# A change to a kernel

A Trainium2 kernel in raw Bass. Each change is traced through the code before it is run; then its result is given, and at the end why.

## The inputs

From the reference program:

~~~python
D_MODEL = 1024
BATCH = 1
SEQ = 512
DEPTH = 2
CHUNK = 64
HEAD_DIM = 64
GROUP_WIDTH = D_MODEL // 4
N_HEADS = GROUP_WIDTH // HEAD_DIM
ROPE_THETA = 10000.0
NEG_INF = -1e30
A_PREV_CHUNKS = 8
REL_CLIP = 128
MLA_NOPE_DIM = HEAD_DIM
MLA_ROPE_DIM = HEAD_DIM // 2
MLA_V_DIM = HEAD_DIM
MLA_Q_RANK = 192
MLA_KV_RANK = 128
Q_BLOCK = 128
SWA_WINDOW = 128
SWA_PREV_CHUNKS = SWA_WINDOW // CHUNK
SWA_KV_HEADS = 2
MEM_LEN = 256
MEM_HEADS = 4
SPLIT_WIDTHS = (
    GROUP_WIDTH, GROUP_WIDTH, GROUP_WIDTH, GROUP_WIDTH,
    MLA_Q_RANK, MLA_KV_RANK, MLA_ROPE_DIM, GROUP_WIDTH,
    GROUP_WIDTH, SWA_KV_HEADS * HEAD_DIM, SWA_KV_HEADS * HEAD_DIM, GROUP_WIDTH,
    GROUP_WIDTH, GROUP_WIDTH,
)
PROJ_WIDTH = sum(SPLIT_WIDTHS)
MIX_WIDTH = D_MODEL
FOURIER_WIDTH = MIX_WIDTH // 2
N_HEADS_2 = (MIX_WIDTH - FOURIER_WIDTH) // HEAD_DIM
N_KV_HEADS = 2
KV_GROUP = N_HEADS_2 // N_KV_HEADS
WINDOW = 128
BLOCK = 128
D_FF = 2816
CONV_WIDTH = 3
EPS = 1e-6
def setup_inputs(seed=0):
    out = dict(first_inputs(seed))
    for name, value in second_inputs(seed + 1).items():
        if name != "x":
            out[name + "_2"] = value
    return out
def setup_inputs(seed=0):
    import zlib
    import numpy as np
    out = dict(_drawn_inputs(seed))
    spreads = {}
    factors = {'rel_bias': 5.623,
     'mla_q_norm': 8.0,
     'w_uq': 2.736,
     'mla_kv_norm': 8.0,
     'swa_sinks': 8.0,
     'norm1_2': 3.302,
     'b_fourier_2': 3.193,
     'q_norm_2': 7.105,
     'k_norm_2': 7.786,
     'sink_2': 8.0,
     'g_fourier_out_2': 6.106,
     'g_attn_out_2': 5.27,
     'norm2_2': 5.481,
     'conv_b_2': 5.363}
    for name, (base, spread) in spreads.items():
        noise = np.random.default_rng([zlib.crc32(name.encode()), seed]).standard_normal(out[name].shape)
        drawn = base * np.exp(spread * noise) if base else spread * noise
        out[name] = __import__('jax').numpy.asarray(drawn.astype(out[name].dtype))
    for name, factor in factors.items():
        out[name] = (out[name] * factor).astype(out[name].dtype)
    return out
~~~

## The kernel

This version passes the check below. Parts that the changes do not touch are left out, as marked.

~~~python
from contextlib import ExitStack
import numpy as np
import concourse.bass as bass
from concourse import mybir
ALU = mybir.AluOpType
ACT = mybir.ActivationFunctionType
AX = mybir.AxisListType
F32 = mybir.dt.float32
F32R = mybir.dt.float32r
I32 = mybir.dt.int32
P = 128
DEPTH = 2
TOK = 512
DM = 1024
KD = DM // P
# ... lines 16 to 22 left out
SLOT = 2 * 2 * 516
PITCH = SLOT + 48
LINES = 256
W_PHASE = 192
FOLDED = 256
SIN_COLS, EDGE_ROW = 2 * SEQF, 2 * SEQF + 2 * FOLDED
FOLD_COLS = 2 * TOK
UP_WIDTH = 2 * KD * P
HALF_SLOT = KD * P
ALPHA = (2.0 * DEPTH) ** 0.25
NEG = -1e30
RING = 4
# ... lines 35 to 38 left out
def mem_chunk(l, half):
    return 2 * half + 1 if l == 0 else l * B1_CHUNKS + half
def b1_chunk(l, k):
    return 2 * k if l == 0 and k < 2 else l * B1_CHUNKS + 2 + k
def b2_chunk(l, k):
    return B2_FIRST + l * B2_CHUNKS + k
def segments():
# ... lines 46 to 49 left out
    for l in range(DEPTH):
        if l:
            row = b2_chunk(0, 12) + 12 * (l - 1)
# ... lines 53 to 55 left out
            segs.append((b2_chunk(l, 8), 4, SLOT, "mixed", row + 8, True, PIECES))
        c = b2_chunk(l, 12)
        for n, (f0, nf) in enumerate(HALVES):
# ... lines 59 to 61 left out
            segs.append((c + early, nf - early, UP_WIDTH, "up", l * FT + f0 + early, True, 1))
            segs.append((c + nf, KD, nf * P, f"down{n}", l * KD, True, 1))
            c += nf + KD
    return segs
W_IN_TILES = ["aq0", "aq1", "ak0", "ak1", "av0", "av1", "ag0", "ag1", "mq0", "mq1", "mg0", "mg1",
              "bkv", "bq0", "bq1", "ck", "cq0", "cq1", "cv", None, None, None, "cg0", "cg1", "bg0", "bg1"]
# ... lines 68 to 73 stand in the diff
        units += [[], [("u", l, n % TT, n // TT)]]
    units += [[], [("A", l, 1, 0)]] + [[("A", l, cs, i)] for cs, i in ((0, 0), (1, 1), (0, 1))]
    units += [[("pq", l, n)] for n in range(5)]
    for o in range(4):
        units += [[("yP", l, o)], [("yQ", l, o)]]
    units += [[("y_ms", l)]]
# ... lines 80 to 98 left out
def ring_plan():
    plan, uses, at, places = {}, [0] * 8, [0], [0]
    def take(*names, banks=range(RING)):
        for name in names:
            b = banks[at[0] % len(banks)]
            take_on(b, name)
            at[0] += 1
    def take_on(b, name):
        plan[name] = (places[0], b, uses[b])
        places[0] += 1
        uses[b] += 1
    def pair_bank(it):
        return (2, 4)[it["n"] // 2 % 2] + it["par"]
    def interleave(pairs, units, block):
        n, left = 0, list(units)
        for t in range(len(pairs) + 2):
# ... lines 115 to 123 left out
            for _ in range(units_in_step(block, pairs, t)):
                for name in left.pop(0) if left else []:
                    take_on(n % 2, name)
                    n += 1
        assert not left
    for l in range(DEPTH):
        for s in range(2):
            take(*[("w", l, t) for t in W_IN_TILES[2 * s:2 * s + 2]])
            if l == 0:
                take(*[(("mk", "mv")[s], l, t) for t in range(2)])
        take(*[("w", l, t) for t in W_IN_TILES[4:AHEAD]], )
        for b in range(2):
# ... lines 136 to 145 stand in the diff
        if l == 0:
            take(("q", l, 2))
        take_on(5, ("inv_bc", 2 * l))
        if l:
            take(("q", l, 2))
        take(("q", l, 3), ("k", l), ("v", l))
        for b, name in ((2 + l, ("hms", l)), (0, ("u", l, 0, 0)), (3 - l, ("tv2", l)), (5, ("hmt", l)), (1, ("u", l, 1, 0)), (4, ("k_bc", l))):
            take_on(b, name)
        interleave(pairs_block2(l), fourier_units(l), 2)
        for b, name in ((2, ("yf_bc", l)), (3, ("ya_ms", l)), (4, ("ya_bc", l))):
            take_on(b, name)
# ... lines 157 to 168 left out
def vector_columns():
    cols, at = {}, 0
    def add(name, n):
        nonlocal at
        cols[name] = (at, n)
# ... lines 174 to 219 left out
def build(nc, dram, out):
# ... lines 221 to 223 left out
    with ctx:
# ... lines 225 to 234 left out
        w_hi = place("w_hi", [P, 2, PITCH], F32R, phase=W_PHASE)
# ... lines 236 to 238 left out
        w_lo = place("w_lo", [P, 2, PITCH], F32R, phase=W_PHASE)
        at[0] -= 4 * (PITCH - SLOT)
        xt = place("xt", [P, KD, TOK], F32)
        xh = place("xh", [P, KD, TOK], F32R, phase=0)
        xl = place("xl", [P, KD, TOK], F32R)
# ... lines 244 to 246 left out
        tmp = place("tmp", [P, 4, TOK], F32)
        pos_i = place("pos_i", [P, TOK], I32, at[0] - 4 * TOK * 4)
        ident = place("ident", [P, P], F32)
        ones = place("ones", [P, 1], F32)
# ... lines 251 to 263 left out
        stat = place("stat", [P, 8], F32)
        rtok = place("rtok", [P, 8], F32)
# ... lines 266 to 306 left out
        def V(name, k=0, n=1, rows=slice(0, P)):
            c0 = vec_cols[name][0] + k
            return vec[rows, c0:c0 + n]
        banks = [ctx.enter_context(nc.psum_tensor(f"ring{i}", [P, 512], F32)) for i in range(RING)]
# ... lines 311 to 314 left out
        def S(name):
            if name not in sems:
                sems[name] = ctx.enter_context(nc.semaphore(name))
            return sems[name]
# ... lines 319 to 331 left out
        def bank(name):
            return banks[ring[name][1]]
        def wait_full(eng, name, i=None, per=0):
            v = ring[name][0] + 1
            eng.wait_ge(S("ring_full"), v if i is None else i * per + v)
        def freed(name):
            return S(f"ring_freed{ring[name][1]}")
        def wait_taken(eng, name, i=None, per=0):
            v = ring[name][2] + 1
            eng.wait_ge(freed(name), v if i is None else i * per + v)
# ... lines 342 to 345 left out
        def q_of(it, sub):
            b, t, lo = it["branch"], it["pair"], 64 * it["par"]
            cols = slice(sub["qt"] * P, sub["qt"] * P + P)
# ... lines 349 to 351 left out
        def k_of(it, sub):
            b, t, lo, cols = it["branch"], it["pair"], 64 * it["par"], slice(sub["k0"] * P, (sub["k0"] + sub["nb"]) * P)
# ... lines 354 to 387 left out
        def _(sp):
            def swap_halves(dst, src, rows, half, name):
                for first in range(rows.start, rows.stop, 2 * half):
                    for a, b in ((first, first + half), (first + half, first)):
                        sp.dma_start(dst[a:a + half], src[b:b + half]).then_inc(S(name), 16)
# ... lines 393 to 418 left out
            def load(slot, chunk, row, use, width, kind, reuse, by_act, pieces):
                if reuse:
                    sp.wait_ge(S("w_split"), chunk(-1))
                sp.dma_start(w_stage[:, slot, 0:width], dram[kind][row]).then_inc(S(f"w_landed{slot}"), 16)
# ... lines 423 to 438 left out
        def _(pool):
            pool.wait_ge(S("one_row_set"), 1)
            def split(slot, chunk, row, use, width, kind, reuse, by_act, pieces):
                if not by_act:
                    pool.wait_ge(S(f"w_landed{slot}"), use(0) * 16 + 16)
                    if reuse:
                        pool.wait_ge(S("w_used"), chunk(-1))
                    for n in range(pieces):
                        cols = slice(n * width // pieces, (n + 1) * width // pieces)
# ... lines 448 to 453 left out
                if by_act == "fold":
                    source, width = w_fold, 2 * FOLD_COLS
                    pool.wait_ge(S(f"w_landed{slot}"), use(0) * 16 + 16)
                    for n in range(pieces):
                        first = n % (pieces // 2) * 2 * FOLD_COLS // pieces
                        cols = slice(first, first + 2 * FOLD_COLS // pieces)
                        mirrored = slice(FOLD_COLS + first, FOLD_COLS + first + 2 * FOLD_COLS // pieces)
                        ins = nc.gpsimd.tensor_tensor(w_fold[:, mirrored if 2 * n >= pieces else cols], w_stage[:, slot, cols],
                                                      w_stage[:, slot, mirrored], ALU.subtract if 2 * n >= pieces else ALU.add)
                    ins.then_inc(S("w_folded"), 1)
# ... lines 464 to 471 stand in the diff
                    if pieces == 2 and n == 0:
                        ins.then_inc(S("half_split"), 1)
                ins.then_inc(S("w_split"), 1)
            stream_loop(pool, split)
        @block.tensor
        def _(pe):
            used = [False]
            def begin_chunk(c, by_halves=False):
                if by_halves:
                    pe.wait_ge(S("half_split"), c)
                else:
                    pe.wait_ge(S("w_split"), c + 1)
                used[0] = not isinstance(c, int) or c >= 1
            def mm(o, lhs, rhs, start, stop, last=False):
                ins = nc.tensor.matmul(o, lhs, rhs, start=start, stop=stop, skip_group_check=True)
                if last:
                    ins.then_inc(S("ring_full"), 1)
                elif used[0]:
                    ins.then_inc(S("w_used"), 1)
                    used[0] = False
                return ins
            def r3(o, lh, ll, rh, rl, start, stop, last=False):
                mm(o, ll, rh, start, False)
                mm(o, lh, rl, False, False)
                mm(o, lh, rh, False, stop, last)
            def acquire(name, i=None, per=0):
                v = ring[name][2]
                if v > 0:
                    pe.wait_ge(freed(name), v if i is None else i * per + v)
                return bank(name)
            def wtile(arr, slot, k, t):
                return arr[:, slot, k * 256 + t * P:k * 256 + t * P + P]
# ... lines 504 to 518 left out
            def attention(pairs, l, block, between):
                N = len(pairs)
                for t in range(N + 2):
# ... lines 522 to 532 left out
                    if t >= 2:
# ... lines 534 to 543 left out
                        for n, sub in enumerate(it["subs"]):
                            cols = slice(sub["qt"] * P, sub["qt"] * P + P)
# ... lines 546 to 552 left out
                    if 1 <= t <= N:
                        for it in pairs[t - 1]:
# ... lines 555 to 558 left out
                            ins.then_inc(S("ring_full"), 1)
# ... lines 560 to 591 left out
            def mean(name, col, tiles, ready, first=True, last=True):
                o = acquire(name) if first else bank(name)
                for k, x in enumerate(tiles):
                    ready(k)
                    rows = x.shape[0]
                    for t in range(TT):
                        ins = nc.tensor.matmul(o[:, col + t:col + t + 1], x[:, t * P:t * P + P], ones[0:rows, 0:1],
                                               start=(first and k == 0 and t == 0), stop=(k == len(tiles) - 1), skip_group_check=True)
                if last:
                    ins.then_inc(S("ring_full"), 1)
            def spread(name, r, col):
                o = acquire(name)
                for t in range(TT):
                    ins = nc.tensor.transpose(o[:, t * P:t * P + P], r[:, col + t:col + t + 1].to_broadcast([P, P]), ident[:, :])
                ins.then_inc(S("ring_full"), 1)
            def after(name, first):
                return lambda k: pe.wait_ge(S(name), first + k + 1)
# ... lines 609 to 682 left out
            def fourier(l, c0):
# ... lines 684 to 734 left out
                for ot in range(4):
# ... lines 736 to 743 left out
                    for k in range(2):
                        w = slice(FOLD_COLS + k * TOK + ot * P, FOLD_COLS + k * TOK + ot * P + P)
                        r3(o[:, 0:SEQF], w_hi[:, c % 2, w], w_lo[:, c % 2, w], pq_h[:, k, :], pq_l[:, k, :], k == 0, k == 1, k == 1)
# ... lines 747 to 749 left out
                mean(("y_ms", l), 0, [y_squares[0], y_squares[3]], lambda k: None)
                yield
                yield
                mean(("ya_ms", l), 0, ya_squares[0:1], after("ya_sum", 2 * l + 1), last=False)
                yield
            def memory(l, half, t):
# ... lines 756 to 761 stand in the diff
                        pe.wait_ge(S("mem_split"), KD * l + k + 1)
                    if half == 0:
                        r3(o[:, 0:MEM], wtile(w_hi, c % 2, k, t), wtile(w_lo, c % 2, k, t), mem_h[:, k, :], mem_l[:, k, :],
                           k == 0, k == KD - 1, k == KD - 1)
                    else:
                        r3(o[:, 0:MEM], mem_h[:, k, t * P:t * P + P], mem_l[:, k, t * P:t * P + P],
                           w_hi[:, c % 2, k * 256:k * 256 + 256], w_lo[:, c % 2, k * 256:k * 256 + 256],
                           k == 0, k == KD - 1, k == KD - 1)
            for l in range(DEPTH):
                for s in range(2):
                    c = b1_chunk(l, s)
# ... lines 773 to 777 left out
                    if l == 0:
                        for t in range(2):
                            memory(l, s, t)
                c0 = b1_chunk(l, 2) - 2
                with pe.Fori(0, AHEAD // 4 - 1) as i:
                    for s in range(2, 4):
                        begin_chunk(i * 2 + (c0 + s), by_halves=l == 0)
                        for t in range(2):
                            proj(("w", l, W_IN_TILES[2 * s + t]), (c0 + s) % 2, t, i, 1, other_half=i * 2 + (c0 + s) if l + t == 0 else None)
                pe.wait_ge(S("const_loaded"), 16 * 4)
# ... lines 788 to 823 stand in the diff
                    pe.wait_ge(S("norm_inv"), 2 * l + 1)
                    spread(("inv_bc", 2 * l), rtok, 0)
                def mean_square():
                    mean(("ms", 2 * l), 0, [g[:, 0, :]], after("sq_sum", (KD - 1) * (2 * l + 1) - 1))
                begin_chunk(c0)
                if l == 0:
                    used[0] = False
                    o = [acquire(("q", l, t)) for t in range(2)]
# ... lines 832 to 856 left out
                ins.then_inc(S("ring_full"), 1)
                def head_columns():
# ... lines 859 to 862 left out
                    ins.then_inc(S("ring_full"), 1)
# ... lines 864 to 870 left out
                ins.then_inc(S("ring_full"), 1)
# ... lines 872 to 880 left out
                ins.then_inc(S("ring_full"), 1)
# ... lines 882 to 885 left out
                for n in range(KD // 2):
# ... lines 887 to 889 left out
                    for k, t in [(k, t) for k in range(KD) for t in range(2)] if n == 0 else [(k, t) for t in range(2) for k in range(KD)]:
                        if n == 0 and t == 0:
                            pe.wait_ge(S("mix_split"), KD * (DEPTH + l) + k + 1)
# ... lines 893 to 931 left out
        def _(act):
# ... lines 933 to 940 left out
            def round_chunk(c, width=SLOT, half=None, folded=None):
                first, last = (0, width) if half is None else (half * width // 2, (half + 1) * width // 2)
                source = w_stage[:, c % 2, :] if folded is None else w_fold
                if half != 1:
                    if folded is None:
                        act.wait_ge(S(f"w_landed{c % 2}"), c // 2 * 16 + 16)
                    else:
                        act.wait_ge(S("w_folded"), folded + 1)
                    if c >= 2:
                        act.wait_ge(S("w_used"), c - 1)
                ins = A(w_hi[:, c % 2, first:last], source[:, first:last], ACT.Copy)
                if half != 0:
                    ins.then_inc(S("w_hi_done"), 1)
# ... lines 954 to 967 left out
            def take_memory(l, half, t):
                name = (("mk", "mv")[half], l, t)
                wait_full(act, name)
                A((km, vm)[half][:, t, :], bank(name)[:, 0:MEM], ACT.Copy).then_inc(freed(name), 1)
# ... lines 972 to 976 left out
            def attention(pairs, l, block, take_sums, after_out, between):
                N = len(pairs)
                for t in range(N + 4):
# ... lines 980 to 986 left out
                    if t < N:
                        for it in pairs[t]:
# ... lines 989 to 992 left out
                            for sub in it["subs"]:
                                cols = slice(sub["off"], sub["off"] + sub["nb"] * P)
                                ins = A(probs[:, n % 3, cols], bank(("S", n))[:, cols], ACT.Exp, bias=per_row(neg_max, it, sub),
                                        scale=1.0 if it["branch"] == "M" else -1.0, accum_out=per_row(row_sum, it, sub))
# ... lines 997 to 1008 left out
            def evac(name, dst, func=ACT.Copy, rows=slice(0, P), cols=slice(0, TOK), **kw):
                wait_full(act, name)
                A(dst, bank(name)[rows, cols], func, **kw).then_inc(freed(name), 1)
            for l in range(DEPTH):
# ... lines 1013 to 1043 left out
                def token_major(name, dst):
                    wait_full(act, name)
                    A(dst, bank(name)[:, :].rearrange("p (j c) -> p j c", j=TT), ACT.Copy).then_inc(freed(name), 1)
                for t in range(2):
                    token_major(("tv", l, f"av{t}"), va[:, :, t * P:t * P + P])
                def later_projections():
# ... lines 1050 to 1058 left out
                    for n, k, name, rows, sq_rows in ((3, 2, "bkv", P, P), (7, 0, "bq0", P, P), (11, 1, "bq1", 96, 64)):
# ... lines 1060 to 1064 left out
                        A(tmp[0:sq_rows, k, :], bank(w(name))[0:sq_rows, :], ACT.Square).then_inc(freed(w(name)), 1)
# ... lines 1066 to 1112 left out
                    for t in range(2):
                        yield from until(53 + 8 * t)
                        evac(w(f"bg{t}"), g[:, 2 + t, :], ACT.Silu)
# ... lines 1116 to 1119 left out
                ahead = l + 1 < DEPTH
                if ahead:
                    load(mem_f[:, :, :], dram["mem"], "mem_loaded")
                    load_bias(l + 1)
                round_chunk(b1_chunk(l, 14))
                round_chunk(b1_chunk(l, 15))
# ... lines 1126 to 1160 stand in the diff
                        A(g[:, k, :], xt[:, k, :], ACT.Square).then_inc(S("norm_sq"), 1)
            for l in range(DEPTH):
                def norm_std(name, n=4, scale=1.0):
                    wait_full(act, name)
                    A(stat[:, 0:n], bank(name)[:, 0:n], ACT.Sqrt, bias=V("eps6"), scale=scale).then_inc(freed(name), 1)
                norm_std(("ms", 2 * l))
                for t in range(5):
                    name = ("q", l, t) if t < 4 else ("k", l)
                    wait_full(act, name)
                    A(head_sq(t), bank(name)[:, :], ACT.Square).then_inc(S("head_sq"), 1)
# ... lines 1171 to 1175 left out
                A(head_inv[:, 4, :, :], head_inv[:, 4, :, :], ACT.Sqrt, bias=V("eps6")).then_inc(S("head_std"), 1)
                name = ("tv2", l)
                wait_full(act, name)
                A(v2[:, :, :], bank(name)[:, :].rearrange("p (j c) -> p j c", j=TT), ACT.Copy).then_inc(freed(name), 1)
                def u_side(n):
                    name = ("u", l, n % TT, n // TT)
                    wait_full(act, name)
                    A(eo[:, n % 2, 0, :], bank(name)[:, P:2 * P], ACT.Copy, scale=rtok[:, n % TT:n % TT + 1]).then_inc(S("u_side"), 1)
# ... lines 1184 to 1191 left out
                def fourier():
# ... lines 1193 to 1217 left out
                    def square(ot):
                        wait_taken(act, ("yQ", l, ot))
                        A(y_squares[ot], g[:, ot, :], ACT.Square).then_inc(S("y_sq"), 1)
                    for ot in range(4):
                        name = ("yP", l, ot)
                        wait_full(act, name)
                        A(yp[:, ot % 2, :], bank(name)[:, 0:SEQF], ACT.Identity, bias=V(("bf", l), ot)).then_inc(freed(name), 1)
# ... lines 1225 to 1236 left out
                def square_pair(it):
                    k = it["tile"]
                    act.wait_ge(S("out_taken"), it["o"] + 1)
                    A(ya_squares[k], g[:, 4 + k, :], ACT.Square).then_inc(S("ya_sq"), 1)
# ... lines 1241 to 1243 left out
                for k in range(KD):
                    act.wait_ge(S("mix_normed"), KD * l + k + 1)
                    A(mix_h[:, k, :], g[:, k, :], ACT.Copy).then_inc(S("mix_hi"), 1)
                    if k == 1:
                        wait_full(act, ("ya_ms", l))
                        A(stat[:, 4:8], bank(("ya_ms", l))[:, 0:4], ACT.Sqrt, bias=V("eps6"), scale=2.0).then_inc(freed(("ya_ms", l)), 1)
                    if k in (1, 2):
                        round_chunk(b2_chunk(l, 9), half=k - 1)
                def prepare_norm(names, gain, gl, k):
                    wait_taken(act, names(k))
                    A(g[:, k, :], xt[:, k, :], ACT.Square).then_inc(S("norm_sq"), 1)
                    A(xh[:, k, :], xt[:, k, :], ACT.Copy, scale=V((gain, gl), k)).then_inc(S("x_hi"), 1)
# ... lines 1256 to 1267 left out
                for h, (f0, nf) in enumerate(HALVES):
                    def glu(i, first, width):
                        for s in range(2):
                            f = FT * l + f0 + first + s
                            taps = i * 2 + (f0 + first + s)
                            for v, kind in enumerate(("gate", "val")):
                                act.wait_ge(S("normed"), i * 4 + (2 * f + v + 1))
                                A(g[:, 4 * s + 2 + v, :], bank((kind, l, f0 + first + s))[:, :], ACT.Identity, bias=convw[:, l, taps, 4 * v + 3:4 * v + 4],
                                  scale=convw[:, l, taps, 4 * v + 1:4 * v + 2]).then_inc(S("tap_done"), 1)
# ... lines 1277 to 1311 left out
        def _(dve):
# ... lines 1313 to 1400 left out
            def mask_and_max(it, sub, l):
# ... lines 1402 to 1416 left out
                return v.tensor_tensor_reduce(out=blocks, in0=blocks, in1=masks[:, 5 + m0:5 + m0 + nb, :],
                                              scale=head_inv[:, it["pair"], sub["qt"], it["par"]:it["par"] + 1],
                                              scalar=neg_sink[:, l, 4 + h:5 + h], op0=ALU.add, op1=ALU.min, accum_out=top)
            sinks = [0]
            def row_sums(pair):
# ... lines 1422 to 1428 left out
                v.reciprocal(row_inv[:, it["o"] % 2, :], sums).then_inc(S("inv_ready"), 1)
            def out_lo(l, n):
                k = OUT_ORDER[n]
                dve.wait_ge(S("mix_hi"), 8 * l + n + 1)
                v.tensor_tensor(xl[:, k, :], g[:, k, :], xh[:, k, :].bitcast(F32), ALU.subtract).then_inc(S("mix_split"), 1)
            def square_sum(n, k):
# ... lines 1435 to 1437 left out
                v.tensor_tensor(g[:, 0, :], g[:, 0, :], g[:, k, :], ALU.add).then_inc(S("sq_sum"), 1)
# ... lines 1439 to 1449 left out
            for l in range(DEPTH):
# ... lines 1451 to 1455 left out
                def later_projections():
# ... lines 1457 to 1463 left out
                    v.reciprocal(rtok[:, :], stat[:, :]).then_inc(S("lat_inv"), 1)
# ... lines 1465 to 1467 left out
                    v.scalar_tensor_tensor(out=raw[:, 0, :], in0=raw[:, 0, :], scalar=V(("gq", l)), in1=bank(name)[:, :],
                                           op0=ALU.mult, op1=ALU.mult).then_inc(S("lat_normed"), 1)
                    v.scalar_tensor_tensor(out=raw[0:64, 1, :], in0=raw[0:64, 1, :], scalar=V(("gq", l), 1, 1, slice(0, 64)),
                                           in1=bank(name)[0:64, :], op0=ALU.mult, op1=ALU.mult).then_inc(S("lat_normed"), 1)
                    dve.wait_ge(S("lat_normed"), 3 * l + 2)
                    dve.sem_inc(freed(name), 1)
                    name = ("lat_kv", l)
                    wait_full(dve, name)
                    v.scalar_tensor_tensor(out=raw[:, 2, :], in0=raw[:, 2, :], scalar=V(("gkv", l)), in1=bank(name)[:, :],
                                           op0=ALU.mult, op1=ALU.mult).then_inc(S("lat_normed"), 1)
                    dve.wait_ge(S("lat_normed"), 3 * l + 3)
                    dve.sem_inc(freed(name), 1)
# ... lines 1480 to 1486 left out
                    for k, (j, rows) in enumerate(((0, P), (1, 64), (2, P))):
                        dve.wait_ge(S("lat_hi"), 3 * l + k + 1)
                        v.tensor_tensor(lat_l[0:rows, j, :], raw[0:rows, j, :], lat_h[0:rows, j, :].bitcast(F32), ALU.subtract).then_inc(S("lat_split"), 1)
# ... lines 1490 to 1503 left out
                def scale_gate(it):
# ... lines 1505 to 1514 left out
                    v.tensor_tensor(g[:, tile, :], bank(name)[:, :], g[:, tile, :], ALU.mult).then_inc(freed(name), 1)
                def gate_pair(it, part):
                    n, tile = it["o"] % 8, it["tile"]
                    if part == 0:
                        wait_taken(dve, ("bc", it["o"]))
                        dve.wait_ge(S("pv_done"), it["n"] + 1)
                        v.tensor_tensor(g[:, tile, :], o_bank[it["o"] % 2][:, :], g[:, tile, :], ALU.mult).then_inc(S("out_taken"), 1)
# ... lines 1522 to 1561 stand in the diff
                    for k in range(1, KD):
                        square_sum(0, k)
            for l in range(DEPTH):
                def norm_inv(n):
                    wait_taken(dve, ("ms", n))
                    v.reciprocal(rtok[:, 0:4], stat[:, 0:4]).then_inc(S("norm_inv"), 1)
                    name = ("inv_bc", n)
                    wait_full(dve, name)
                    v.tensor_copy(tmp[:, 0, :], bank(name)[:, :]).then_inc(freed(name), 1)
                    wait_taken(dve, name)
                def sum_squares(name, squares, k):
# ... lines 1573 to 1575 left out
                    v.tensor_tensor(squares[0], squares[0], squares[k], ALU.add).then_inc(S(f"{name}_sum"), 1)
                def branch_norm(k):
                    bc = ("yf_bc" if k < 4 else "ya_bc", l)
                    wait_full(dve, bc)
                    v.scalar_tensor_tensor(out=g[:, k, :], in0=g[:, k, :], scalar=V(("gf" if k < 4 else "ga", l), k % 4), in1=bank(bc)[:, :],
                                           op0=ALU.mult, op1=ALU.mult).then_inc(S("mix_normed"), 1)
                def mix_lo(k):
                    dve.wait_ge(S("mix_hi"), KD * (DEPTH + l) + k + 1)
                    v.tensor_tensor(mix_l[:, k, :], g[:, k, :], mix_h[:, k, :].bitcast(F32), ALU.subtract).then_inc(S("mix_split"), 1)
                norm_inv(2 * l)
                dve.wait_ge(S("tables_loaded"), 48)
                def scaled(t):
                    name = ("q", l, t) if t < 4 else ("k", l)
                    dve.wait_ge(S("head_sq"), 5 * l + t + 1)
                    v.scalar_tensor_tensor(out=q2[:, t, :] if t < 4 else k2[:, :], in0=bank(name)[:, :], scalar=V(("qn" if t < 4 else "kn", l)),
                                           in1=tmp[:, 0, :], op0=ALU.mult, op1=ALU.mult).then_inc(freed(name), 1)
# ... lines 1592 to 1604 left out
                v.tensor_tensor(tmp[:, 3, :], bank(name)[:, :], tmp[:, 0, :], ALU.mult).then_inc(freed(name), 1)
# ... lines 1606 to 1612 left out
                v.tensor_tensor(head_inv[:, 4, :, :], cells[:, 0, :, 2:4], rtok[:, 4:8].unsqueeze(2).to_broadcast([P, TT, 2]),
                                ALU.mult).then_inc(freed(name), 1)
                wait_taken(dve, name)
                dve.sem_inc(S("head_ms"), 1)
                dve.wait_ge(S("head_std"), l + 1)
                step(v.reciprocal(head_inv[:, :, :, :], head_inv[:, :, :, :]))
                v.tensor_scalar(head_inv[:, 0:4, :, :], head_inv[:, 0:4, :, :], -1.0, None, ALU.mult).then_inc(S("head_inv"), 1)
# ... lines 1620 to 1622 left out
                v.tensor_tensor(k2[:, :], k2[:, :], bank(name)[:, :], ALU.mult).then_inc(freed(name), 1)
                def u_fold(n):
# ... lines 1625 to 1629 left out
                    ins.then_inc(freed(name), 1)
                def parts(tile, n):
                    return tile[:, n % TT, :].rearrange("p (s c) -> p s c", s=2)[:, :, n // TT * P:n // TT * P + P]
                def u_lo(n):
                    dve.wait_ge(S("u_hi"), 2 * TT * l + n + 1)
                    v.tensor_tensor(parts(u_l, n), eo[:, n % 2, 1:3, :], parts(u_h, n).bitcast(F32), ALU.subtract).then_inc(S("u_split"), 1)
                for n in range(2):
                    u_fold(n)
                def fourier():
# ... lines 1639 to 1649 left out
                    for k, (cs, i) in enumerate(((1, 0), (0, 0), (1, 1), (0, 1))):
                        name = ("A", l, cs, i)
                        dve.wait_ge(S("a_hi"), 4 * l + k + 1)
                        v.tensor_tensor(a_l[:, 2 * cs + i, :], bank(name)[:, 0:SEQF], a_h[:, 2 * cs + i, :].bitcast(F32),
                                        ALU.subtract).then_inc(freed(name), 1)
                        yield
                    for n in range(5):
                        name, rows = ("pq", l, n), slice(0, P if n < 4 else 1)
                        dve.wait_ge(S("pq_hi"), 5 * l + n + 1)
                        v.tensor_tensor(pq_l[rows, n, :], bank(name)[rows, 0:SEQF], pq_h[rows, n, :].bitcast(F32),
                                        ALU.subtract).then_inc(freed(name), 1)
# ... lines 1661 to 1761 left out
def head_cols(heads, first=0):
# ... lines 1763 to 1765 left out
def layouts(i):
# ... lines 1767 to 1769 left out
    mixed = []
    mem_kv = lambda l, half: padded(tiles_of(x["w_mem_kv"][l][:, half * 256:half * 256 + 256]))
    c_order = [0, 2, 1, 3]
    for l in range(DEPTH):
        w = x["w_in"][l]
        cols = {}
        for name, first in (("aq", 0), ("ak", 256), ("av", 512), ("ag", 768), ("bg", 1376), ("mq", 2400), ("mg", 2656)):
            for t in range(2):
                cols[f"{name}{t}"] = w[:, first + t * P:first + t * P + P]
        for name, first in (("cq", 1632), ("cg", 2144)):
# ... lines 1780 to 1856 left out
    cols, n = vector_columns()
# ... lines 1858 to 1869 left out
        put(("lng", l), by_tile(x["ln_gain"][l]))
# ... lines 1871 to 1895 left out
~~~

## The check

Each version is built for the chip and then run in the instruction-level simulator with its race detector on. The run must end, and the outputs must be finite and agree with the reference within bounds. A version can fail by a data race, a semaphore race, a deadlock, NaN or inf, wrong values, a read of memory that it has not written, or a refusal by the build. The simulator fills memory that was never written with NaN and refuses most reads of bytes that still belong to an earlier tile.

## Change 1, to the kernel above

~~~diff
--- before.py
+++ after.py
@@ -68,6 +68,7 @@
 AHEAD = 12
 CHUNK_CQ, CHUNK_CV, CHUNK_U, CHUNK_CG, CHUNK_BG = 8, 9, 10, 11, 12
 OUT_ORDER = [0, 1, 6, 7, 4, 5, 2, 3]
+SHIFT_TILES = KD // 2
 def fourier_units(l):
     units = []
     for n in range(2, 2 * TT):
@@ -136,10 +137,13 @@
             take_on(4 + b, ("tv", l, f"av{b}"))
         at[0] += 2
         interleave(pairs_block1(l), b1_units(l), 1)
-        take(*[("wout", l, t) for t in range(KD)])
-        ahead = l + 1 < DEPTH
-        take(*[("mk", l + 1, 0)] * ahead, ("mean_bc", l), *[("mk", l + 1, 1), ("mv", l + 1, 0)] * ahead, ("var", l), ("ln_bc", l),
-             *[("mv", l + 1, 1)] * ahead)
+        take(*[("wout", l, t) for t in range(SHIFT_TILES)])
+        take_on(4, ("shift", l))
+        take(*[("wout", l, t) for t in range(SHIFT_TILES, KD)])
+        take_on(5, ("mean_bc", l))
+        take_on(4, ("var", l))
+        if l + 1 < DEPTH:
+            take(*[(kind, l + 1, t) for kind in ("mk", "mv") for t in range(2)])
     for l in range(DEPTH):
         take(("q", l, 0), ("q", l, 1))
         take_on(4, ("ms", 2 * l))
@@ -464,8 +468,6 @@
                 pool.wait_ge(S("w_hi_done"), chunk(1))
                 if not reuse:
                     pool.wait_ge(S("w_split"), 1)
-                if kind == "mixed" and isinstance(row, int) and row == b2_chunk(0, 1):
-                    pool.wait_ge(S("centred"), KD * DEPTH)
                 for n in range(pieces):
                     cols = slice(n * width // pieces, (n + 1) * width // pieces)
                     ins = nc.gpsimd.tensor_tensor(w_lo[:, slot, cols], source[:, cols], w_hi[:, slot, cols].bitcast(F32), ALU.subtract)
@@ -756,6 +758,8 @@
                 c = mem_chunk(l, half)
                 if t == 0:
                     begin_chunk(c)
+                    if half == 0 and l > 0:
+                        used[0] = False
                 o = acquire((("mk", "mv")[half], l, t))
                 for k in range(KD):
                     if t + half == 0:
@@ -788,36 +792,37 @@
                 for t in range(2):
                     transpose_all(("tv", l, f"av{t}"), ("w", l, f"av{t}"), qb[:, t, :])
                 attention(PAIRS[l], l, 1, later_projections(l, c0))
-                c = c0 + 13
-                with pe.Fori(0, 2) as i:
-                    for s in range(2):
-                        begin_chunk(i * 2 + (c + s))
+                def over_partitions(o, x, start, stop):
+                    return nc.tensor.matmul(o[:, :], ones[:, 0:1].to_broadcast([P, P]), x, start=start, stop=stop, skip_group_check=True)
+                for t in range(KD):
+                    c = c0 + 13 + t // 2
+                    if t % 2 == 0:
+                        begin_chunk(c)
+                    o = acquire(("wout", l, t))
+                    for n, k in enumerate(OUT_ORDER):
+                        if t == 0:
+                            pe.wait_ge(S("mix_split"), KD * l + n + 1)
+                        if t == SHIFT_TILES and n == KD // 2:
+                            shift = acquire(("shift", l))
+                            pe.wait_ge(S("res_sum"), 5 * l + 3)
+                            over_partitions(shift, tmp[:, 1, :], True, True).then_inc(S("ring_full"), 1)
+                        if t == KD - 1 and n == KD - 3:
+                            squares = acquire(("var", l))
+                            pe.wait_ge(S("sq_part"), (KD - 2) * (l + 1))
+                            over_partitions(squares, g[:, 0, :], True, False)
+                        r3(o[:, :], wtile(w_hi, c % 2, k, t % 2), wtile(w_lo, c % 2, k, t % 2), xh[:, k, :], xl[:, k, :],
+                           n == 0, n == KD - 1, n == KD - 1)
+                o = acquire(("mean_bc", l))
+                pe.wait_ge(S("res_sum"), 5 * l + 5)
+                over_partitions(o, tmp[:, 1, :], True, False).then_inc(S("w_used"), 1)
+                wait_taken(pe, ("wout", l, KD - 1))
+                over_partitions(o, xt[:, KD - 1, :], False, True).then_inc(S("ring_full"), 1)
+                pe.wait_ge(S("centred_sq"), KD * (l + 1))
+                over_partitions(squares, g[:, KD - 1, :], False, True).then_inc(S("ring_full"), 1)
+                if l + 1 < DEPTH:
+                    for half in range(2):
                         for t in range(2):
-                            o = acquire(("wout", l, 2 * s + t), i, 1)
-                            for n, k in enumerate(OUT_ORDER):
-                                if s + t == 0:
-                                    pe.wait_ge(S("mix_split"), KD * l + n + 1)
-                                r3(o[:, :], wtile(w_hi, (c + s) % 2, k, t), wtile(w_lo, (c + s) % 2, k, t), xh[:, k, :], xl[:, k, :],
-                                   n == 0, n == KD - 1, n == KD - 1)
-                ahead = l + 1 < DEPTH
-                if ahead:
-                    memory(l + 1, 0, 0)
-                o = acquire(("mean_bc", l))
-                pe.wait_ge(S("res_sum"), (KD - 2) * (l + 1))
-                ins = nc.tensor.matmul(o[:, :], ones[:, 0:1].to_broadcast([P, P]), g[:, 0, :], start=True, stop=False, skip_group_check=True)
-                if not ahead:
-                    ins.then_inc(S("w_used"), 1)
-                wait_taken(pe, ("wout", l, KD - 1))
-                nc.tensor.matmul(o[:, :], ones[:, 0:1].to_broadcast([P, P]), xt[:, KD - 1, :], start=False, stop=True,
-                                 skip_group_check=True).then_inc(S("ring_full"), 1)
-                if ahead:
-                    memory(l + 1, 0, 1)
-                    memory(l + 1, 1, 0)
-                mean(("var", l), 0, [g[:, k, :] for k in range(0, KD, 2)], after("centred_sum", KD // 2 * l))
-                pe.wait_ge(S("ln_inv"), l + 1)
-                spread(("ln_bc", l), rtok, 0)
-                if ahead:
-                    memory(l + 1, 1, 1)
+                            memory(l + 1, half, t)
             for l in range(DEPTH):
                 c0 = b2_chunk(l, 0)
                 def spread_norm():
@@ -1126,35 +1131,42 @@
                 if ahead:
                     split_memory(l + 1)
                 round_chunk(b1_chunk(l, 16))
-                if ahead:
-                    for half in range(2):
-                        round_chunk(mem_chunk(l + 1, half))
-                    take_memory(l + 1, 0, 0)
-                else:
+                if not ahead:
                     act.wait_ge(S("rope_done"), 11 * DEPTH)
                     load(cos64[:, :], dram["cos_w"], "tables_loaded")
                     load(sin64[:, :], dram["sin_w"], "tables_loaded")
                     load(head_ones[:, :], dram["head_ones"], "tables_loaded")
-                if not ahead:
-                    for n in range(2):
-                        round_chunk(b2_chunk(0, n))
+                evac(("shift", l), tmp[:, 0, :], scale=float(KD // SHIFT_TILES))
                 for k in range(KD):
-                    act.wait_ge(S("centred"), KD * l + k + 1)
+                    if k < SHIFT_TILES:
+                        act.wait_ge(S("centred"), SHIFT_TILES * l + k + 1)
+                    else:
+                        wait_taken(act, ("wout", l, k))
                     A(g[:, k, :], xt[:, k, :], ACT.Square).then_inc(S("centred_sq"), 1)
+                    if k == 4:
+                        round_chunk(mem_chunk(l + 1, 0) if ahead else b2_chunk(0, 0))
                 if ahead:
-                    take_memory(l + 1, 0, 1)
-                    round_chunk(b1_chunk(l + 1, 0))
-                    take_memory(l + 1, 1, 0)
-                evac(("var", l), stat[:, 4:8], ACT.Sqrt, cols=slice(0, 4), bias=V("eps5"))
+                    round_chunk(mem_chunk(l + 1, 1))
+                wait_full(act, ("mean_bc", l))
+                A(tmp[:, 2, :], bank(("mean_bc", l))[:, :], ACT.Square).then_inc(S("mean_sq"), 1)
+                wait_taken(act, ("var", l))
+                A(tmp[:, 3, :], tmp[:, 3, :], ACT.Sqrt, bias=V("eps5")).then_inc(S("ln_std"), 1)
                 for k in range(KD):
                     act.wait_ge(S("ln_scaled"), KD * l + k + 1)
                     chain.step(A(xt[:, k, :], xt[:, k, :], ACT.Identity, bias=V(("lnb", l), k)))
-                    if l + 1 < DEPTH:
+                    if ahead:
                         A(xh[:, k, :], xt[:, k, :], ACT.Copy).then_inc(S("x_hi"), 1)
+                        if k in (0, 2):
+                            take_memory(l + 1, 0, k // 2)
+                        if k == 1:
+                            round_chunk(b1_chunk(l + 1, 0))
                     else:
                         A(xh[:, k, :], xt[:, k, :], ACT.Copy, scale=V(("g1", 0), k)).then_inc(S("x_hi"), 1)
+                        if k == 3:
+                            round_chunk(b2_chunk(0, 1))
                 if ahead:
-                    take_memory(l + 1, 1, 1)
+                    for t in range(2):
+                        take_memory(l + 1, 1, t)
                     round_chunk(b1_chunk(l + 1, 1))
                 else:
                     for k in range(KD):
@@ -1522,40 +1534,73 @@
                     elif n == 7:
                         out_lo(l, n)
                 attention(PAIRS[l], l, 1, gate_pair, later_projections(), scale_gate)
-                def centred_pair(k):
-                    dve.wait_ge(S("centred_sq"), KD * l + k + 1)
-                    v.tensor_tensor(g[:, k - 1, :], g[:, k - 1, :], g[:, k, :], ALU.add).then_inc(S("centred_sum"), 1)
                 if l + 1 < DEPTH:
                     memory_lo(l + 1)
+                def residual(k):
+                    wait_full(dve, ("wout", l, k))
+                    if k < SHIFT_TILES:
+                        ins = v.scalar_tensor_tensor(out=xt[:, k, :], in0=xt[:, k, :], scalar=ALPHA, in1=bank(("wout", l, k))[:, :],
+                                                     op0=ALU.mult, op1=ALU.add)
+                    else:
+                        dve.wait_ge(S("shifted"), (KD - SHIFT_TILES) * l + k - SHIFT_TILES + 1)
+                        ins = v.tensor_tensor(xt[:, k, :], xt[:, k, :], bank(("wout", l, k))[:, :], ALU.add)
+                    ins.then_inc(freed(("wout", l, k)), 1)
+                def add_to_sum(k, first):
+                    for j in (k - 1, k):
+                        wait_taken(dve, ("wout", l, j))
+                    if k - first >= 2:
+                        dve.wait_ge(S("res_sum"), 5 * l + (k - 1 if first == 0 else 5 - 1))
+                    v.tensor_tensor(tmp[:, 1, :], xt[:, first, :] if k == first + 1 else tmp[:, 1, :], xt[:, k, :], ALU.add).then_inc(S("res_sum"), 1)
+                def add_square(k):
+                    dve.wait_ge(S("centred_sq"), KD * l + k + 1)
+                    if k >= 2:
+                        dve.wait_ge(S("sq_part"), (KD - 2) * l + k - 1)
+                    v.tensor_tensor(g[:, 0, :], g[:, 0, :], g[:, k, :], ALU.add).then_inc(S("sq_part"), 1)
+                def shift_ahead(k):
+                    v.scalar_tensor_tensor(out=xt[:, k, :], in0=xt[:, k, :], scalar=ALPHA, in1=tmp[:, 0, :], op0=ALU.mult,
+                                           op1=ALU.subtract).then_inc(S("shifted"), 1)
+                def centre(k):
+                    v.tensor_tensor(xt[:, k, :], xt[:, k, :], bank(("mean_bc", l))[:, :], ALU.subtract).then_inc(S("mean_taken"), 1)
+                for k in range(SHIFT_TILES):
+                    residual(k)
+                    if k >= 1:
+                        add_to_sum(k, 0)
+                wait_taken(dve, ("shift", l))
+                for k in (4, 5):
+                    shift_ahead(k)
+                for k in range(SHIFT_TILES):
+                    v.tensor_tensor(xt[:, k, :], xt[:, k, :], tmp[:, 0, :], ALU.subtract).then_inc(S("centred"), 1)
+                residual(4)
+                for k in (6, 7):
+                    shift_ahead(k)
+                for k in range(1, 4):
+                    add_square(k)
+                residual(5)
+                add_to_sum(5, 4)
+                add_square(4)
+                add_square(5)
+                residual(6)
+                add_to_sum(6, 4)
+                add_square(6)
+                residual(7)
+                wait_taken(dve, ("wout", l, KD - 1))
+                wait_full(dve, ("var", l))
+                dve.wait_ge(S("mean_sq"), l + 1)
+                v.tensor_tensor(tmp[:, 3, :], bank(("var", l))[:, :], tmp[:, 2, :], ALU.subtract).then_inc(freed(("var", l)), 1)
+                for k in range(3):
+                    centre(k)
+                dve.wait_ge(S("ln_std"), l + 1)
+                v.reciprocal(tmp[:, 3, :], tmp[:, 3, :]).then_inc(S("ln_inv"), 1)
+                dve.wait_ge(S("ln_inv"), l + 1)
                 for k in range(KD):
-                    wait_full(dve, ("wout", l, k))
-                    v.scalar_tensor_tensor(out=xt[:, k, :], in0=xt[:, k, :], scalar=ALPHA, in1=bank(("wout", l, k))[:, :], op0=ALU.mult,
-                                           op1=ALU.add).then_inc(freed(("wout", l, k)), 1)
-                    if 1 <= k < KD - 1:
-                        for j in (k - 1, k):
-                            wait_taken(dve, ("wout", l, j))
-                        if k >= 2:
-                            dve.wait_ge(S("res_sum"), (KD - 2) * l + k - 1)
-                        v.tensor_tensor(g[:, 0, :], xt[:, 0, :] if k == 1 else g[:, 0, :], xt[:, k, :], ALU.add).then_inc(S("res_sum"), 1)
-                wait_full(dve, ("mean_bc", l))
-                for k in range(KD):
-                    wait_taken(dve, ("wout", l, k))
-                    v.tensor_tensor(xt[:, k, :], xt[:, k, :], bank(("mean_bc", l))[:, :], ALU.subtract).then_inc(S("centred"), 1)
-                    if k >= 3 and k % 2 == 1:
-                        centred_pair(k - 2)
-                centred_pair(KD - 1)
-                dve.wait_ge(S("centred"), KD * (l + 1))
-                dve.sem_inc(freed(("mean_bc", l)), 1)
-                wait_taken(dve, ("var", l))
-                v.reciprocal(rtok[:, 0:4], stat[:, 4:8]).then_inc(S("ln_inv"), 1)
-                wait_full(dve, ("ln_bc", l))
-                for k in range(KD):
-                    v.scalar_tensor_tensor(out=xt[:, k, :], in0=xt[:, k, :], scalar=V(("lng", l), k), in1=bank(("ln_bc", l))[:, :],
+                    dve.wait_ge(S("mean_taken"), KD * l + k + 1)
+                    v.scalar_tensor_tensor(out=xt[:, k, :], in0=xt[:, k, :], scalar=V(("lng", l), k), in1=tmp[:, 3, :],
                                            op0=ALU.mult, op1=ALU.mult).then_inc(S("ln_scaled"), 1)
+                    if k + 3 < KD:
+                        centre(k + 3)
                     if k >= 2:
                         x_lo(k - 2, None if l + 1 < DEPTH else ("g1", 0))
-                dve.wait_ge(S("ln_scaled"), KD * (l + 1))
-                dve.sem_inc(freed(("ln_bc", l)), 1)
+                dve.sem_inc(freed(("mean_bc", l)), 1)
                 for k in range(KD - 2, KD):
                     x_lo(k, None if l + 1 < DEPTH else ("g1", 0))
                 if l + 1 == DEPTH:
~~~

### Trace

**Step 1, the hunks.**
- Constant `SHIFT_TILES` = 4.
- `ring_plan`: wout 0..3 on the ring, shift on bank 4, wout 4..7, mean_bc on 5, var on 4, then mk/mv of the next layer. `ln_bc` goes.
- Pool: a `centred` wait goes.
- `memory`: `used[0] = False` for half 0, l > 0.
- PE: wout loop unrolled; matmuls for shift, var and mean_bc; memory last.
- Act: shift evacuation to `tmp[:, 0]`, squares, `mean_sq`, `ln_std`, moved roundings and takes.
- DVE: new residual, sum, square and centring order over `xt`, `g`, `tmp` 0..3, with `res_sum`, `sq_part`, `shifted`, `centred`, `mean_taken`.

**Step 2, do plan places match PE's `ring_full` order?** Plan: wout 0..3, shift, wout 4..7, mean_bc, var, mk0, mk1, mv0, mv1. PE signals shift inside t=4 at n=4, before wout 4's last matmul. mean_bc signals before `squares`' second matmul, and `memory` runs half then t. The orders agree. On bank 4, var is acquired at t=7, after shift, and waits for Act's `evac`.

**Step 3, ring phase.** In layer 0 the count is 8+8+2 = 18, so wout 0..7 take banks 2,3,0,1,2,3,0,1 and mk0..mv1 take 2,3,0,1. Layer 1 begins at 30, and its wout at 30+4+8+2 = 44, bank 0. Block 2 begins at 52: q0,q1,q2,q3,k,v on 0,1,2,3,0,1, where the old start was phase 2. `hms` (2) now waits on q2, `u` (0) on k, `tv2` (3) on q3, the second `u` (1) on v. In the old plan hms waited on k, so k's release did not need hms. v is released at the `tmp[:, 3, :]` product, printed before the `cells` product. The calls of `scaled` are left out, in lines 1592 to 1604 or 1606 to 1612, both ahead of that product. No printed line makes a cycle. Rotation of a four-tile `Fori` keeps a period of four.

**Step 4, `w_used`.** Chunk c's first matmul brings it to c. Layer 0's wout chunks are 15..18. The mean_bc matmul raises it to 19, and chunk 19 (mem half 0) is barred from a second increment by `used[0] = False`. Chunk 20 raises it to 20. In layer 1 wout is 34..37, mean_bc gives 38, and block 2's first chunk keeps its own `used[0] = False` at l == 0. Balanced. The increment is on a matmul that comes after wout 7's reads in PE order, and matmuls complete in order.

**Step 5, can the roundings block?** Act's `round_chunk(19)` after k=4 needs `w_used` ≥ 18, at t=6's first matmul. PE reaches t=6 with bank 0 freed by residual(2). `round_chunk(20)` needs 19, from mean_bc, which needs `res_sum` 5. DVE's `add_square(6)` needs Act's seventh square, issued before that rounding. Chunk 21 at ln k=1 needs 20: PE runs mk0, mk1 and starts mv0 on banks freed by wout 4, 5, 6, so no Act take is needed. Chunk 22 needs 21: the first w tile takes bank 2, released at k=0. In layer 1, chunk 38 needs 37 at t=6, and chunk 39 at k=3 needs 38. No cycle.

**Step 6, is the removed Pool wait needed for `w_lo`?** Chunk 39 writes slot 1, last read by chunk 37. Pool still waits `w_hi_done`, and Act waited `w_used` ≥ 38 before writing. That closes it; `at[0] -= 4 * (PITCH - SLOT)` overlaps only padding with `xt`.

**Step 7, sums.** `res_sum`: k=1,2,3 give 5l+1..3; k=5 and 6 give 5l+4 and 5. Waits: k=2 on 5l+1, k=3 on 5l+2, k=6 on 5l+4. PE waits 5l+3 and 5l+5. Does k=5 overwrite `tmp[:, 1]` under PE's read? `wait_taken(dve, ("shift", l))` precedes it, and Act's evacuation followed the matmul. `sq_part`: k=1..6 give 6l+1..6; k=6 waits 6l+5; PE waits 6(l+1). At t=7, n=5 that needs squares through 6, hence wout 6 only. No dependence on wout 7.

**Step 8, same-engine reads on DVE.** The Trainium skill's VectorE page says DRAIN does not make a read-after-write safe, so each needs a wait. Centring 0..3 reads `xt` after `wait_taken` in `add_to_sum`. residual(4..7) waits `shifted` 4l+1..4, in order 4,5,6,7. `centre(0..3)` is covered by `centred_sq`, which followed `centred`. Tiles 4, 5, 6 are covered by `add_to_sum`'s waits, and 7 by the explicit one. The scaling loop waits `mean_taken` 8l+k+1; `centre(k + 3)` runs ahead. The reciprocal waits `ln_std`, and the scaling loop after it waits `ln_inv`.

**Step 9, overwrites across engines.** `centre` overwrites `xt` that Act squared and PE read. `wait_full(var)` follows PE's `centred_sq` ≥ 8(l+1) and the mean_bc matmul. Act overwrites `g[:, 0]` after shift is full, which lies behind PE's wait for all eight `mix_split`. `xh` is rewritten after mean_bc is full, hence after wout 7. `tmp[:, 2]` is read under `mean_sq`, and `tmp[:, 3]` is handed over by freed(var). The aliases of `mem_h` and `mem_l` are left out; nothing is assumed about them.

**Step 10, PSUM.** `squares` stays open in bank 4 while wout 7 and mean_bc use banks 1 (or 3 in layer 1) and 5. The Trainium skill's PSUM page has the start flag clear only its own bank, so the partial sum survives. Act reads mean_bc before DVE does (`mean_sq`), so the two do not collide. The final `dve.sem_inc(freed(mean_bc))` is a sequencer operation, but the loop has waited `mean_taken` 8(l+1) by then. All centre reads are complete.

**Step 11, values.** `ones` is 1/1024, as the plain `mean_bc` use and the `scale=2.0` for 512 features imply. Shift is sum/1024 × 8/4, the mean of tiles 0..3. Those tiles then sum to zero over partitions, so omitting them from mean_bc is exact up to rounding. Tiles 4..7 become alpha·x − shift + wout. Variance is E[x²] − mean² of shifted values, then Sqrt with eps5 and reciprocal. The mean is subtracted from every tile by `centre`. Correct, with little cancellation.

**Step 12, operands and leftovers.** The broadcast ones operand was already a matmul operand; each DVE instruction has at most one PSUM input; in the changed lines PSUM outputs come from PE only. `stat[:, 4:8]` is no longer written here, and block 1 and `ya_ms` write their own. Other waiters on `centred` in unseen lines cannot be judged.

**Step 13, weighing.** No fault is found. The riskiest new access is the reuse of `tmp[:, 1]` for the second sum, closed by `wait_taken(dve, ("shift", l))`. Remaining doubt is the shifted ring phase in block 2 and unseen aliases. The forecast is that the version passes.

Verdict before the run: it passes the check (chance of passing: 80 in 100).

### Result

The version passed the check.

## Why change 1 passed

A near version failed with a data race:

~~~text
PsumBankConflict: PSUM bank conflict (core 0): Activation READ(scores1) and the earlier DVE READ(scores1) both use PSUM bank 5, partitions 0-31, and nothing orders them: the earlier instruction is DVE instruction #307 and engine Activation is only synchronized with DVE instructions through #305.
Prior Instruction I-10661 : DVE TensorTensor out=[dt.float32@xt_52_set+512:[[4096, 128], [1, 512]]] in=[dt.float32@xt_52_set+512:[[4096, 128], [1, 512]], dt.float32@scores1_set:[[512, 128], [1, 512]]] op=AluOpType.subtract  update:S[mean_taken]++1
[cut]
~~~

From that version to this one:

~~~diff
--- before.py
+++ after.py
@@ -1585,11 +1585,9 @@
                 residual(7)
                 wait_taken(dve, ("wout", l, KD - 1))
-                wait_full(dve, ("mean_bc", l))
-                centre(0)
-                centre(1)
                 wait_full(dve, ("var", l))
                 dve.wait_ge(S("mean_sq"), l + 1)
                 v.tensor_tensor(tmp[:, 3, :], bank(("var", l))[:, :], tmp[:, 2, :], ALU.subtract).then_inc(freed(("var", l)), 1)
-                centre(2)
+                for k in range(3):
+                    centre(k)
                 dve.wait_ge(S("ln_std"), l + 1)
                 v.reciprocal(tmp[:, 3, :], tmp[:, 3, :]).then_inc(S("ln_inv"), 1)
~~~

The easiest place to break is the mean's bank. `take_on(5, ("mean_bc", l))` puts the mean in bank 5, and two engines read it there. Act does so in `A(tmp[:, 2, :], bank(("mean_bc", l))[:, :], ACT.Square).then_inc(S("mean_sq"), 1)`, DVE in every `centre(k)`. Both are allowed once the bank is full, so `wait_full` cannot order one reader against the other.

In this version `dve.wait_ge(S("mean_sq"), l + 1)` stands before the variance subtraction and before `for k in range(3): centre(k)`. The increment sits on Act's own read, so that read has finished when the first `centre` starts, and Act does not read the mean again in that layer.

The near version issued `centre(0)` and `centre(1)` after `wait_full(dve, ("mean_bc", l))` alone, ahead of that wait. The message names bank 5, an Activation read, and a DVE subtract on `xt_52_set+512` that increments `mean_taken`: tile 1, so `centre(1)`. The Activation instruction is not printed; it is likely the Square above. The rule that two reads by different engines may conflict is in the message. The Trainium skill's PSUM page states it too, and reports it measured on trn2 for a ScalarE read with a VectorE read. Neither version was run on a chip.

The trace in hindsight. Step 10 decided it: "Act reads mean_bc before DVE does (`mean_sq`)" is the very order whose absence failed the near version. It took one sentence, while step 13 called the reuse of `tmp[:, 1]` the riskiest access. Recounted: wout banks 2,3,0,1 in layer 0 and 0,1,2,3 in layer 1; chunks 15 to 18 and 34 to 37; `res_sum` five per layer; `sq_part` six. The pass settles, in the simulator, the shifted ring phase of step 3, the aliases left open in step 9 and the unseen `centred` waiters of step 12. Step 3's release of `v`, step 11's value of `ones` and step 12's block 1 writer of `stat` rested on left-out lines or inference; the `ya_ms` writer is printed.

To carry over. When a change lets two engines read one PSUM bank, look for a wait that orders the two reads against each other; a wait that the matmul has filled the bank orders neither.
